# PSUM pools re-split for the projection and LRU phase, with gate weights loaded earlier and rope tables built later

A Trainium2 kernel in Tile, reviewed for correctness before it was run.

## The reference

~~~python
import math
import jax, jax.numpy as jnp
from jax import lax
import numpy as np
D_MODEL = 1024
BATCH = 1
SEQ = 1024
DEPTH = 1
MEM_LEN = 256
EPS = 1e-6
LRU_WIDTH = 512
LRU_BLOCKS = 8
LRU_BLOCK = LRU_WIDTH // LRU_BLOCKS
CONV_WIDTH = 4
LRU_C = 8.0
MLA_HEADS = 8
QK_NOPE = 64
QK_ROPE = 32
QK_HEAD = QK_NOPE + QK_ROPE
V_DIM = 64
Q_LORA = 256
KV_LORA = 128
MLA_WIDTH = MLA_HEADS * V_DIM
ROPE_THETA = 10000.0
Q_BLOCK = 128
MIX_WIDTH = LRU_WIDTH + MLA_WIDTH
OFF_Y = LRU_WIDTH
OFF_CQ = 2 * LRU_WIDTH
OFF_CKV = OFF_CQ + Q_LORA
OFF_KR = OFF_CKV + KV_LORA
IN_COLS = OFF_KR + QK_ROPE
MEM_HEADS = 4
MEM_HEAD_DIM = 128
MEM_WIDTH = MEM_HEADS * MEM_HEAD_DIM
D_FF = 2816
FFN_CONV = 3
kernel_name = "hybrid_rglru_mla_memxattn_convffn_encoder"
def rms_norm(x, g):
    xf = x.astype(jnp.float32)
    y = xf * lax.rsqrt(jnp.mean(xf * xf, axis=-1, keepdims=True) + EPS)
    return (y * g.astype(jnp.float32)).astype(x.dtype)
def depthwise_conv(x, w, b, left, right):
    S = x.shape[1]
    xp = jnp.pad(x, ((0, 0), (left, right), (0, 0)))
    out = xp[:, 0:S] * w[0] + b
    for k in range(1, w.shape[0]):
        out = out + xp[:, k:k + S] * w[k]
    return out
def rope_tables(positions):
    inv = ROPE_THETA ** (-jnp.arange(0, QK_ROPE, 2, dtype=jnp.float32) / QK_ROPE)
    ang = positions.astype(jnp.float32)[..., None] * inv
    return jnp.cos(ang), jnp.sin(ang)
def apply_rope(t, cos, sin):
    half = QK_ROPE // 2
    c = cos[:, :, None, :].astype(t.dtype)
    s = sin[:, :, None, :].astype(t.dtype)
    t1, t2 = t[..., :half], t[..., half:]
    return jnp.concatenate([t1 * c - t2 * s, t1 * s + t2 * c], axis=-1)
def block_diag(x, w):
    B_, S_, _ = x.shape
    xb = x.reshape(B_, S_, LRU_BLOCKS, LRU_BLOCK)
    return jnp.einsum('bsnc,ncd->bsnd', xb, w).reshape(B_, S_, LRU_WIDTH)
def rg_lru(x, w_a, b_a, w_i, b_i, lam, reverse):
    r = jax.nn.sigmoid((block_diag(x, w_a) + b_a).astype(jnp.float32))
    i = jax.nn.sigmoid((block_diag(x, w_i) + b_i).astype(jnp.float32))
    log_a = -LRU_C * r * jax.nn.softplus(-lam.astype(jnp.float32))
    a = jnp.exp(log_a)
    mult = jnp.sqrt(-jnp.expm1(2.0 * log_a))
    b = mult * (i * x.astype(jnp.float32))
    def combine(lhs, rhs):
        a_l, b_l = lhs
        a_r, b_r = rhs
        return a_l * a_r, a_r * b_l + b_r
    _, h = lax.associative_scan(combine, (a, b), reverse=reverse, axis=1)
    return h
def mla_attention(proj, cos, sin, q_a_norm, w_uq, kv_a_norm, w_ukv, q_norm, k_norm):
    B_, S_, _ = proj.shape
    c_q = rms_norm(proj[..., OFF_CQ:OFF_CKV], q_a_norm)
    c_kv = rms_norm(proj[..., OFF_CKV:OFF_KR], kv_a_norm)
    k_rope = proj[..., OFF_KR:IN_COLS]
    q = (c_q @ w_uq).reshape(B_, S_, MLA_HEADS, QK_HEAD)
    kv = (c_kv @ w_ukv).reshape(B_, S_, MLA_HEADS, QK_NOPE + V_DIM)
    k_nope, v = kv[..., :QK_NOPE], kv[..., QK_NOPE:]
    k_rope_h = jnp.broadcast_to(k_rope[:, :, None, :], (B_, S_, MLA_HEADS, QK_ROPE))
    k = jnp.concatenate([k_nope, k_rope_h], axis=-1)
    q = rms_norm(q, q_norm)
    k = rms_norm(k, k_norm)
    q = jnp.concatenate([q[..., :QK_NOPE], apply_rope(q[..., QK_NOPE:], cos, sin)], axis=-1)
    k = jnp.concatenate([k[..., :QK_NOPE], apply_rope(k[..., QK_NOPE:], cos, sin)], axis=-1)
    scale = QK_HEAD ** -0.5
    kh = k.transpose(0, 2, 1, 3)
    vh = v.transpose(0, 2, 1, 3)
    nb = S_ // Q_BLOCK
    qb = q.transpose(0, 2, 1, 3).reshape(B_, MLA_HEADS, nb, Q_BLOCK, QK_HEAD).transpose(2, 0, 1, 3, 4)
    def attend(q_blk):
        s = jnp.einsum('bhqd,bhkd->bhqk', q_blk, kh).astype(jnp.float32) * scale
        p = jax.nn.softmax(s, axis=-1)
        return jnp.einsum('bhqk,bhkd->bhqd', p.astype(vh.dtype), vh)
    o = lax.map(attend, qb)
    return o.transpose(1, 0, 3, 2, 4).reshape(B_, S_, MLA_WIDTH)
def memory_cross_attention(h, mem_n, w_q, w_kv, q_norm, k_norm, w_o):
    B_, S_, _ = h.shape
    M = mem_n.shape[1]
    q = (h @ w_q).reshape(B_, S_, MEM_HEADS, MEM_HEAD_DIM)
    kv = mem_n @ w_kv
    k = kv[..., :MEM_WIDTH].reshape(B_, M, MEM_HEADS, MEM_HEAD_DIM)
    v = kv[..., MEM_WIDTH:].reshape(B_, M, MEM_HEADS, MEM_HEAD_DIM)
    q = rms_norm(q, q_norm)
    k = rms_norm(k, k_norm)
    s = jnp.einsum('bqhd,bkhd->bhqk', q, k).astype(jnp.float32) * (MEM_HEAD_DIM ** -0.5)
    p = jax.nn.softmax(s, axis=-1)
    o = jnp.einsum('bhqk,bkhd->bqhd', p.astype(v.dtype), v).reshape(B_, S_, MEM_WIDTH)
    return o @ w_o
def hybrid_layer(x, mem, cos, sin, attn_norm, w_in, lru_conv_w, lru_conv_b, lru_w_a, lru_b_a,
                 lru_w_i, lru_b_i, lru_lambda, q_a_norm, w_uq, kv_a_norm, w_ukv, mla_q_norm,
                 mla_k_norm, lru_out_norm, mla_out_norm, w_out, mem_attn_norm, mem_norm, w_mem_q,
                 w_mem_kv, mem_q_norm, mem_k_norm, w_mem_o, ffn_norm, w_up, ffn_conv_w, ffn_conv_b,
                 w_down):
    h = rms_norm(x, attn_norm)
    proj = h @ w_in
    xr = proj[..., :OFF_Y]
    yg = proj[..., OFF_Y:OFF_CQ]
    xf = depthwise_conv(xr, lru_conv_w[0], lru_conv_b[0], CONV_WIDTH - 1, 0)
    xb = depthwise_conv(xr, lru_conv_w[1], lru_conv_b[1], 0, CONV_WIDTH - 1)
    hf = rg_lru(xf, lru_w_a[0], lru_b_a[0], lru_w_i[0], lru_b_i[0], lru_lambda[0], False)
    hb = rg_lru(xb, lru_w_a[1], lru_b_a[1], lru_w_i[1], lru_b_i[1], lru_lambda[1], True)
    lru_out = (hf + hb).astype(x.dtype) * jax.nn.gelu(yg)
    mla_out = mla_attention(proj, cos, sin, q_a_norm, w_uq, kv_a_norm, w_ukv, mla_q_norm, mla_k_norm)
    mixed = jnp.concatenate([rms_norm(lru_out, lru_out_norm), rms_norm(mla_out, mla_out_norm)], axis=-1)
    x = x + mixed @ w_out
    x = x + memory_cross_attention(rms_norm(x, mem_attn_norm), rms_norm(mem, mem_norm),
                                   w_mem_q, w_mem_kv, mem_q_norm, mem_k_norm, w_mem_o)
    gu = rms_norm(x, ffn_norm) @ w_up
    gu = depthwise_conv(gu, ffn_conv_w, ffn_conv_b, FFN_CONV // 2, FFN_CONV // 2)
    g, u = gu[..., :D_FF], gu[..., D_FF:]
    x = x + (jax.nn.silu(g) * u) @ w_down
    return x
def setup_inputs(seed: int = 0) -> dict:
    key = jax.random.key(seed)
    ks = iter(jax.random.split(key, 40))
    f32 = jnp.float32
    def w(shape, fan_in):
        return jax.random.normal(next(ks), (DEPTH,) + shape, f32) * (fan_in ** -0.5)
    def gain(shape):
        return 1.0 + 0.05 * jax.random.normal(next(ks), (DEPTH,) + shape, f32)
    def bias(shape):
        return 0.01 * jax.random.normal(next(ks), (DEPTH,) + shape, f32)
    x = jax.random.normal(next(ks), (BATCH, SEQ, D_MODEL), f32)
    mem = jax.random.normal(next(ks), (BATCH, MEM_LEN, D_MODEL), f32)
    positions = jnp.broadcast_to(jnp.arange(SEQ, dtype=jnp.int32)[None, :], (BATCH, SEQ))
    u = jax.random.uniform(next(ks), (DEPTH, 2, LRU_WIDTH), f32, 0.9, 0.999)
    s = u ** (1.0 / LRU_C)
    lru_lambda = jnp.log(s) - jnp.log1p(-s)
    return {
        "x": x,
        "mem": mem,
        "positions": positions,
        "attn_norm": gain((D_MODEL,)),
        "w_in": w((D_MODEL, IN_COLS), D_MODEL),
        "lru_conv_w": w((2, CONV_WIDTH, LRU_WIDTH), CONV_WIDTH),
        "lru_conv_b": bias((2, LRU_WIDTH)),
        "lru_w_a": w((2, LRU_BLOCKS, LRU_BLOCK, LRU_BLOCK), LRU_BLOCK),
        "lru_b_a": bias((2, LRU_WIDTH)),
        "lru_w_i": w((2, LRU_BLOCKS, LRU_BLOCK, LRU_BLOCK), LRU_BLOCK),
        "lru_b_i": bias((2, LRU_WIDTH)),
        "lru_lambda": lru_lambda,
        "q_a_norm": gain((Q_LORA,)),
        "w_uq": w((Q_LORA, MLA_HEADS * QK_HEAD), Q_LORA),
        "kv_a_norm": gain((KV_LORA,)),
        "w_ukv": w((KV_LORA, MLA_HEADS * (QK_NOPE + V_DIM)), KV_LORA),
        "mla_q_norm": gain((QK_HEAD,)),
        "mla_k_norm": gain((QK_HEAD,)),
        "lru_out_norm": gain((LRU_WIDTH,)),
        "mla_out_norm": gain((MLA_WIDTH,)),
        "w_out": w((MIX_WIDTH, D_MODEL), MIX_WIDTH),
        "mem_attn_norm": gain((D_MODEL,)),
        "mem_norm": gain((D_MODEL,)),
        "w_mem_q": w((D_MODEL, MEM_WIDTH), D_MODEL),
        "w_mem_kv": w((D_MODEL, 2 * MEM_WIDTH), D_MODEL),
        "mem_q_norm": gain((MEM_HEAD_DIM,)),
        "mem_k_norm": gain((MEM_HEAD_DIM,)),
        "w_mem_o": w((MEM_WIDTH, D_MODEL), MEM_WIDTH),
        "ffn_norm": gain((D_MODEL,)),
        "w_up": w((D_MODEL, 2 * D_FF), D_MODEL),
        "ffn_conv_w": w((FFN_CONV, 2 * D_FF), FFN_CONV),
        "ffn_conv_b": bias((2 * D_FF,)),
        "w_down": w((D_FF, D_MODEL), D_FF),
    }
def reference(x, mem, positions, attn_norm, w_in, lru_conv_w, lru_conv_b, lru_w_a, lru_b_a,
              lru_w_i, lru_b_i, lru_lambda, q_a_norm, w_uq, kv_a_norm, w_ukv, mla_q_norm,
              mla_k_norm, lru_out_norm, mla_out_norm, w_out, mem_attn_norm, mem_norm, w_mem_q,
              w_mem_kv, mem_q_norm, mem_k_norm, w_mem_o, ffn_norm, w_up, ffn_conv_w, ffn_conv_b,
              w_down):
    cos, sin = rope_tables(positions)
    for l in range(DEPTH):
        x = hybrid_layer(x, mem, cos, sin, attn_norm[l], w_in[l], lru_conv_w[l], lru_conv_b[l],
                         lru_w_a[l], lru_b_a[l], lru_w_i[l], lru_b_i[l], lru_lambda[l],
                         q_a_norm[l], w_uq[l], kv_a_norm[l], w_ukv[l], mla_q_norm[l],
                         mla_k_norm[l], lru_out_norm[l], mla_out_norm[l], w_out[l],
                         mem_attn_norm[l], mem_norm[l], w_mem_q[l], w_mem_kv[l], mem_q_norm[l],
                         mem_k_norm[l], w_mem_o[l], ffn_norm[l], w_up[l], ffn_conv_w[l],
                         ffn_conv_b[l], w_down[l])
    return x
_drawn_inputs = setup_inputs
def setup_inputs(seed=0):
    import zlib
    import numpy as np
    out = dict(_drawn_inputs(seed))
    spreads = {}
    factors = {'lru_b_a': 8.0,
     'lru_b_i': 8.0,
     'mem_attn_norm': 8.0,
     'mem_norm': 8.0,
     'mem_q_norm': 8.0,
     'mem_k_norm': 8.0,
     'ffn_conv_b': 50.74,
     'ffn_norm': 8.0}
    for name, (base, spread) in spreads.items():
        noise = np.random.default_rng([zlib.crc32(name.encode()), seed]).standard_normal(out[name].shape)
        drawn = base * np.exp(spread * noise) if base else spread * noise
        out[name] = __import__('jax').numpy.asarray(drawn.astype(out[name].dtype))
    for name, factor in factors.items():
        out[name] = (out[name] * factor).astype(out[name].dtype)
    return out
~~~

## The kernel before

This version passed the check below.

Parts that the change does not touch are left out, as marked.

~~~python
import math
from contextlib import ExitStack
import numpy as np
import concourse.bass as bass
import concourse.tile as tile
from concourse import mybir
from concourse.masks import make_identity
from concourse._compat import with_exitstack
F32 = mybir.dt.float32
F32R = mybir.dt.float32r
I32 = mybir.dt.int32
AF = mybir.ActivationFunctionType
ALU = mybir.AluOpType
AX = mybir.AxisListType
PSUM = bass.MemoryType.PSUM
S = 1024
D = 1024
P = 128
NT = S // P
KD = D // P
LRU = 512
NJ = LRU // P
HEADS = 8
NOPE = 64
ROPE = 32
HALF = ROPE // 2
QKH = NOPE + ROPE
VD = 64
QL = 256
KVL = 128
OFF_CQ = 2 * LRU
LAT = QL + KVL + ROPE
MEM = 256
MH = 4
MHD = 128
MW = MH * MHD
DFF = 2816
NF = DFF // P
EPS = 1e-6
INV_FREQ = [float.fromhex(v) for v in (
# ... lines 41 to 44 left out
def parts(c, bits, n):
    out = []
    for _ in range(n - 1):
        if c == 0.0:
            out.append(0.0)
            continue
        m, e = math.frexp(c)
        h = math.ldexp(round(math.ldexp(m, bits)), e - bits)
        out.append(h)
        c -= h
    out.append(float(np.float32(c)))
    return out
TWO_PI = 2.0 * math.pi
PI_HI = 6.28318530717958647692
TP = parts(PI_HI, 12, 3)
def wrapped(v):
    from decimal import Decimal, getcontext
    getcontext().prec = 60
    tp = Decimal("6.28318530717958647692528676655900576839433879875021164194989")
    r = Decimal(v) % tp
    return float(r - tp if r > tp / 2 else r)
C0 = parts(wrapped(4096), 12, 2)
C1 = parts(wrapped(4096 * 1024), 12, 2)
MAGIC = 12582912.0
@with_exitstack
def trunk_layer(ctx: ExitStack, tc: tile.TileContext, a: dict, out: bass.AP):
    nc = tc.nc
    act, dve, pool, pe = nc.scalar, nc.vector, nc.gpsimd, nc.tensor
    const = ctx.enter_context(tc.tile_pool(name="const", bufs=1))
    big = ctx.enter_context(tc.tile_pool(name="big", bufs=4, side="right", reuse_waits="tile"))
    psA = ExitStack()
    pb2 = psA.enter_context(tc.tile_pool(name="pb2", bufs=2, space=PSUM, reuse_waits="tile"))
    pb1 = psA.enter_context(tc.tile_pool(name="pb1", bufs=4, space=PSUM, reuse_waits="tile"))
    abcd = ExitStack()
    wp = abcd.enter_context(tc.tile_pool(name="wp", bufs=12, reuse_waits="tile"))
    lrs = ExitStack()
    lrup = lrs.enter_context(tc.tile_pool(name="lrup", bufs=1, reuse_waits="tile"))
    ident = const.tile([P, P], F32, name="ident")
    make_identity(nc, ident)
    ones = const.tile([P, 2], F32, name="ones")
    pool.memset(ones, 1.0)
    nhalf = const.tile([P, 16], F32, name="nhalf")
    pool.memset(nhalf, -0.5)
    def f(t):
        return t.bitcast(F32)
    def mm(ps, l, r, start, stop):
        return pe.matmul(ps, lhsT=l, rhs=r, start=start, stop=stop)
    def mm3(ps, lh, ll, rh, rl, start, stop):
        mm(ps, lh, rh, start, False)
        mm(ps, lh, rl, False, False)
        return mm(ps, ll, rh, False, stop)
    def wload(load):
        raw = wp.tile([P, 1024], F32, tag="raw", bufs=2, name="raw")
# ... lines 98 to 102 left out
    def wsplit(raw, n=1024, gains=None, eng="pool"):
        hi = wp.tile([P, 1024], F32R, tag="w", name="whi")
        lo = wp.tile([P, 1024], F32R, tag="w", name="wlo")
# ... lines 106 to 123 left out
    def pairs(raw, src):
        nc.sync.dma_start(raw.rearrange("p (k c) -> p k c", k=2), src.rearrange("(k p) c -> p k c", p=P))
    w_in = a["w_in"][0]
    def w_in_load(c0):
        def load(raw):
            nc.sync.dma_start(raw.rearrange("p (k c) -> p k c", k=KD),
                              w_in[:, c0:c0 + P].rearrange("(k p) c -> p k c", p=P))
        return wload(load)
    bcs = ExitStack()
    bc = bcs.enter_context(tc.tile_pool(name="bc", bufs=1, reuse_waits="tile"))
    ab = ExitStack()
    tp = ab.enter_context(tc.tile_pool(name="tp", bufs=2, reuse_waits="tile"))
    sm = ab.enter_context(tc.tile_pool(name="sm", bufs=2, reuse_waits="tile"))
    gba = tp.tile([P, D], F32, tag="xr", bufs=2, name="gba")
    xts = []
    for t in range(NT):
        xt = tp.tile([P, D], F32, tag=("xf", "xf", "th0", "th0", "th1", "th1", "th1", "a")[t],
                     bufs=4 if 4 <= t < 7 else 2, name="xt")
        nc.sync.dma_start(xt, a["x"][0, t * P:(t + 1) * P, :])
        xts.append(xt)
        if t == 0:
            nc.sync.dma_start(gba, a["attn_norm"][0].partition_broadcast(P))
        if t == 1:
            w_first = wsplit(w_in_load(0), eng="ad")
    w_second = w_in_load(P)
    hT = [[big.tile([P, KD, 512], F32R, tag="big", name=f"hT{h}{s}") for s in range(2)] for h in range(2)]
    scr = lrup.tile([P, NJ, S], F32, tag="lru", name="scr")
    for t in range(NT):
        xt = xts[t]
        ss = sm.tile([P, 1], F32, tag="ss", bufs=4, name="ss")
        act.activation(scr[:, t % 4, :], xt, AF.Square, accum_out=ss)
        rs = sm.tile([P, 1], F32, tag="rs", bufs=4, name="rs")
        rsqrt(rs, ss, D)
        if t < 5:
            dve.scalar_tensor_tensor(xt, xt, rs, gba, ALU.mult, ALU.mult)
        else:
            pool.tensor_mul(xt, xt, gba)
            dve.tensor_scalar(xt, xt, rs, None, ALU.mult)
        h, o = t // 4, (t % 4) * P
        for q in range(2):
            ps = pb1.tile([P, 512], F32, tag="b1", name="psx")
            for k in range(4):
                kk = q * 4 + k
                pe.transpose(ps[:, k * P:(k + 1) * P], xt[:, kk * P:(kk + 1) * P], ident)
            pv = ps.rearrange("p (k c) -> p k c", k=4)
            act.activation(hT[h][0][:, q * 4:q * 4 + 4, o:o + P], pv, AF.Copy)
            last_lo = dve.tensor_sub(hT[h][1][:, q * 4:q * 4 + 4, o:o + P], pv, f(hT[h][0])[:, q * 4:q * 4 + 4, o:o + P])
    RR = tp.tile([P, 6, P], F32, tag="xr", bufs=2, name="RR")
    R1, R2, R3 = RR[:, 0], RR[:, 1], RR[:, 2]
    pool.memset(R1, 0.0)
    rows = {}
    pos = [0]
    def addrows(name, ap, n, w=P):
        r = pos[0]
        rows[name] = r
        pos[0] += n
        nc.sync.dma_start(R1[r:r + n, :w], ap)
    addrows("conv_w", a["lru_conv_w"][0].rearrange("d k (j p) -> (d k j) p", p=P), 32)
    addrows("conv_b", a["lru_conv_b"][0].rearrange("d (j p) -> (d j) p", p=P), 8)
    addrows("b_a", a["lru_b_a"][0].rearrange("d (j p) -> (d j) p", p=P), 8)
    addrows("b_i", a["lru_b_i"][0].rearrange("d (j p) -> (d j) p", p=P), 8)
    addrows("lam", a["lru_lambda"][0].rearrange("d (j p) -> (d j) p", p=P), 8)
    addrows("mem_n", a["mem_norm"][0].rearrange("(j p) -> j p", p=P), 8)
    addrows("mema_n", a["mem_attn_norm"][0].rearrange("(j p) -> j p", p=P), 8)
    addrows("lru_g", a["lru_out_norm"][0].rearrange("(j p) -> j p", p=P), 4)
    addrows("mla_g", a["mla_out_norm"][0].rearrange("(j p) -> j p", p=P), 4)
    addrows("qa_g", a["q_a_norm"][0].rearrange("(j p) -> j p", p=P), 2)
    addrows("kva_g", a["kv_a_norm"], 1)
    addrows("mq_g", a["mem_q_norm"], 1)
    addrows("mk_g", a["mem_k_norm"], 1)
    addrows("q_g", a["mla_q_norm"], 1, QKH)
    addrows("k_g", a["mla_k_norm"], 1, QKH)
    pcols = const.tile([P, P], F32, name="pcols")
    pt = pb1.tile([P, 512], F32, tag="b1", name="ptp")
    pe.transpose(pt[:, :P], R1, ident)
    dve.tensor_copy(pcols, pt[:, :P])
    def col(name, i=0):
        r = rows[name] + i
        return pcols[:, r:r + 1]
    def cols(name, n):
        r = rows[name]
        return pcols[:, r:r + n]
    pool.memset(pcols[NOPE:QKH, rows["q_g"]:rows["q_g"] + 2], 1.0)
    kgs = const.tile([P, 1], F32, name="kgs")
    pool.tensor_scalar(kgs, pcols[:, rows["k_g"]:rows["k_g"] + 1], QKH ** -0.5, 0.0, ALU.mult, ALU.add)
    fcw = const.tile([P, 4 * 44], F32, name="fcw")
    fw = a["ffn_conv_w"][0].rearrange("k (j p) -> (k j) p", p=P)
    nc.sync.dma_start(R2[:88], fw[:88])
    nc.sync.dma_start(R3[:44], fw[88:])
    nc.sync.dma_start(R3[44:88], a["ffn_conv_b"][0].rearrange("(j p) -> j p", p=P))
    pt = pb1.tile([P, 512], F32, tag="b1", name="ptp2")
    pe.transpose(pt[:, :88], R2[:88], ident[:88, :88])
    pe.transpose(pt[:, 88:176], R3[:88], ident[:88, :88])
    dve.tensor_copy(fcw, pt[:, :176])
    fcv = fcw.rearrange("p (k j) -> p k j", k=4)
    pool.tensor_scalar(fcv[:, :, NF:], fcv[:, :, NF:], 0.5, 0.0, ALU.mult, ALU.add)
    posi, posf = RR[:NT, 3].bitcast(I32), RR[:NT, 4]
    nc.sync.dma_start(posi, a["positions"].rearrange("b (t p) -> (b t) p", p=P))
    with tc.issue_after(last_lo.ins):
        dve.tensor_copy(posf, posi)
    pt = pb1.tile([P, 512], F32, tag="b1", name="ptpos")
    pe.transpose(pt[:, :NT], posf, ident[:NT, :NT])
    posc = const.tile([P, NT], F32, name="posc")
    dve.tensor_copy(posc, pt[:, :NT])
    hb = const.tile([P, 16], F32, name="hb")
    pool.tensor_scalar(hb, cols("b_a", 16), 0.5, 0.0, ALU.mult, ALU.add)
    sp4 = const.tile([P, 16], F32, name="sp4")
    lam = cols("lam", 8)
    e8 = RR[:, 5, 0:8]
    y8 = RR[:, 5, 8:16]
    z8 = RR[:, 5, 16:24]
    w8 = RR[:, 5, 24:32]
    pool.tensor_scalar(z8, lam, -1.0, 0.0, ALU.mult, ALU.add)
    dve.tensor_tensor(z8, z8, lam, ALU.min)
    pool.memset(e8, math.e)
    pool.tensor_tensor(y8, e8, z8, ALU.pow)
    pool.tensor_scalar(z8, y8, 2.0, 1.0, ALU.add, ALU.mult)
    dve.reciprocal(z8, z8)
    pool.tensor_mul(z8, z8, y8)
    pool.tensor_mul(w8, z8, z8)
    pool.memset(e8, 1.0 / 15)
    for c in (13, 11, 9, 7, 5, 3, 1):
        pool.tensor_mul(e8, e8, w8)
        pool.tensor_scalar(e8, e8, 1.0 / c, 1.0, ALU.add, ALU.mult)
    pool.tensor_mul(e8, e8, z8)
    pool.tensor_scalar(y8, lam, -1.0, 0.0, ALU.mult, ALU.max)
    pool.tensor_scalar(e8, e8, 8.0, 0.0, ALU.mult, ALU.add)
    pool.tensor_scalar(y8, y8, 4.0, 0.0, ALU.mult, ALU.add)
    pool.tensor_add(sp4[:, :8], e8, y8)
    pool.tensor_scalar(sp4[:, 8:], sp4[:, :8], -1.0, 0.0, ALU.mult, ALU.add)
    sp2 = const.tile([P, 8], F32, name="sp2")
    pool.tensor_scalar(sp2, sp4[:, :8], 0.5, 0.0, ALU.mult, ALU.add)
    def in_proj(c0):
        if c0 == 0:
            hi, lo = w_first
        else:
            hi, lo = wsplit(w_second if c0 == P else w_in_load(c0))
        ps = pb2.tile([P, S], F32, tag="b2", name="psin")
        n = 256 if c0 == 0 else 512
        for c in range(0, S, n):
            h, o = c // 512, c % 512
            for k in range(KD):
                mm3(ps[:, c:c + n], hi[:, k * P:(k + 1) * P], lo[:, k * P:(k + 1) * P],
                    hT[h][0][:, k, o:o + n], hT[h][1][:, k, o:o + n], k == 0, k == KD - 1)
        return ps
    lru = lrup.tile([P, NJ, S], F32, tag="lru", name="lru")
    wg = {}
    def gate_unit(jj):
        w = wp.tile([P, 1024], F32, tag="w", name="wgate")
        pool.memset(w, 0.0)
        rv = w.rearrange("p (j d g c) -> p j d g c", j=2, d=2, g=2)
        for b in range(2):
            for gi, nm in enumerate(("lru_w_a", "lru_w_i")):
                for d in range(2):
                    nc.sync.dma_start(
                        rv[64 * b:64 * b + 64, :, d, gi, 64 * b:64 * b + 64],
                        a[nm][0, d].rearrange("(j b) p c -> b p j c", b=2)[b][:, 2 * jj:2 * jj + 2, :])
        wg[jj] = w
    ssl = const.tile([P, NT], F32, name="ssl")
    ssm = const.tile([P, NT], F32, name="ssm")
    krss = bc.tile([P, NT], F32, name="krss")
    rqC = bc.tile([P, NT, ROPE], F32, name="rqC")
    rqS = bc.tile([P, NT, ROPE], F32, name="rqS")
    krs = bc.tile([P, NT, ROPE], F32, name="krs")
    def group_rs(dst, sq):
        ps = pb1.tile([P, 512], F32, tag="b1", name="pss")
        for t in range(NT):
            pe.matmul(ps[:, 2 * t:2 * t + 2], lhsT=sq[:, t * P:(t + 1) * P], rhs=ones, start=True, stop=True)
        dve.tensor_copy(dst, ps[:, :2 * NT].rearrange("p (t two) -> p t two", two=2)[:, :, 0])
        rsqrt(dst, dst, LRU)
    def xr_stage(j):
        ps = in_proj(j * P)
        xfs = [tp.tile([P, S], F32, tag=("xf", "xr")[j % 2], bufs=2, name="xf") for _ in range(2)]
        cw = [[col("conv_w", (d * 4 + k) * 4 + j) for k in range(4)] for d in range(2)]
        for d in range(2):
            act.activation(xfs[d], ps, AF.Identity, bias=col("conv_b", d * 4 + j), scale=cw[d][3 - 3 * d])
        for n in range(1, 4):
            dve.scalar_tensor_tensor(xfs[0][:, n:], ps[:, :S - n], cw[0][3 - n], xfs[0][:, n:], ALU.mult, ALU.add)
        for n in range(1, 4):
            dve.scalar_tensor_tensor(xfs[1][:, :S - n], ps[:, n:], cw[1][n], xfs[1][:, :S - n], ALU.mult, ALU.add)
        return xfs
    def y_stage(j):
        ps = in_proj(LRU + j * P)
        y = lru[:, j, :]
        t = tp.tile([P, S], F32, tag="yt", bufs=1, name="yt")
        act.activation(t, ps, AF.Square, scale=math.sqrt(0.044715))
        dve.scalar_tensor_tensor(t, t, 1.0, ps, ALU.add, ALU.mult)
        act.activation(t, t, AF.Tanh, scale=math.sqrt(2.0 / math.pi))
        dve.scalar_tensor_tensor(y, t, 1.0, ps, ALU.add, ALU.mult)
    def lru_stage(j, xfs):
        hs = []
        for d in range(2):
            i = d * 4 + j
            xf = xfs[d]
            pss = []
            for h in range(2):
                for g in range(2):
                    ps = pb1.tile([P, 512], F32, tag="b1", name="psg")
                    wo = ((j % 2) * 4 + d * 2 + g) * P
                    sl = slice(h * 512, (h + 1) * 512)
                    mm(ps, wg[j // 2][:, wo:wo + P], xf[:, sl], True, True)
                    pss.append(ps)
            thr = tp.tile([P, S], F32, tag="th0", name="thr")
            thi = tp.tile([P, S], F32, tag="th1", bufs=4, name="thi")
# ... lines 328 to 331 left out
            av = tp.tile([P, S], F32, tag="a", name="av")
# ... lines 333 to 342 left out
            else:
                dve.tensor_tensor_scan(h[:, ::-1], av[:, ::-1], thi[:, ::-1], 0.0, ALU.mult, ALU.add)
            hs.append(h)
        dve.tensor_add(hs[0], hs[0], hs[1])
        y = lru[:, j, :]
        dve.scalar_tensor_tensor(y, hs[0], 0.5, y, ALU.mult, ALU.mult)
    wl_ = []
    def lat_units():
        for kk in range(4):
            def load(raw, kk=kk):
                nc.sync.dma_start(raw[:, :2 * LAT].rearrange("p (k c) -> p k c", k=2),
                                  w_in[kk * 2 * P:(kk + 1) * 2 * P, OFF_CQ:OFF_CQ + LAT].rearrange("(k p) c -> p k c", p=P))
            wl_.append(wunit(load, 2 * LAT))
    cns = sm.tile([P, NT, LAT], F32, tag="cns", bufs=1, name="cns")
    def latents(t):
        h, o = t // 4, (t % 4) * P
        ps = pb2.tile([P, S], F32, tag="b2", name="pslat")
# ... lines 360 to 366 left out
        s2 = sm.tile([P, 2], F32, tag="s2", name="s2")
# ... lines 368 to 374 left out
    def rotated(dst, src, tmp, i, t0, n, nh):
        C = rC[i][:, t0:t0 + n, :].unsqueeze(2).to_broadcast([P, n, nh, ROPE])
        for a_, b_ in ((0, HALF), (HALF, 0)):
            Sb = rS[i][:, t0:t0 + n, a_:a_ + HALF].unsqueeze(2).to_broadcast([P, n, nh, HALF])
            pool.tensor_tensor(tmp[:, :, :, a_:a_ + HALF], src[:, :, :, b_:b_ + HALF], Sb, ALU.mult)
        pool.tensor_tensor(dst, src, C, ALU.mult)
        pool.tensor_add(dst, dst, tmp)
    def rope_tables():
        rtt = tp.tile([P, 8, NT * HALF], F32, tag="yt", bufs=1, name="rtt")
        invf = rtt[:, 7, 64:64 + HALF]
        for i, v in enumerate(INV_FREQ):
            pool.memset(invf[:, i:i + 1], v)
        ang = rtt[:, 6]
# ... lines 388 to 419 left out
        grow = rtt[:, 7, :64].rearrange("p (a b) -> p a b", a=2)
        nc.sync.dma_start(grow[:, 0, :], a["mla_q_norm"][0, NOPE:QKH].partition_broadcast(P))
        nc.sync.dma_start(grow[:, 1, :], a["mla_k_norm"][0, NOPE:QKH].partition_broadcast(P))
        rC, rS = [], []
        for i in range(2):
            if i == 0:
                C, T = rqC, rqS
            else:
                C = krs
                T = sm.tile([P, NT, ROPE], F32, tag="rS", bufs=1, name="rS")
            c3 = v0.rearrange("p (t h) -> p t h", h=HALF)
            s3 = v1.rearrange("p (t h) -> p t h", h=HALF)
            g1 = grow[:, i:i + 1, 0:HALF].to_broadcast([P, NT, HALF])
            g2 = grow[:, i:i + 1, HALF:].to_broadcast([P, NT, HALF])
            dve.tensor_mul(C[:, :, :HALF], c3, g1)
            dve.tensor_mul(C[:, :, HALF:], c3, g2)
            dve.scalar_tensor_tensor(T[:, :, :HALF], s3, -1.0, g2, ALU.mult, ALU.mult)
            dve.tensor_mul(T[:, :, HALF:], s3, g1)
            rC.append(C)
            rS.append(T)
        return rC, rS
    xrs = {0: xr_stage(0)}
    xrs[1] = xr_stage(1)
    gate_unit(0)
    rC, rS = rope_tables()
    y_stage(0)
    lru_stage(0, xrs[0])
    xrs[2] = xr_stage(2)
    y_stage(1)
    gate_unit(1)
    lru_stage(1, xrs[1])
    xrs[3] = xr_stage(3)
    y_stage(2)
    lru_stage(2, xrs[2])
    y_stage(3)
    lru_stage(3, xrs[3])
    lat_units()
    for t in range(NT):
        latents(t)
    wuq = []
    for kk in range(2):
        def load(raw, kk=kk):
            nc.sync.dma_start(raw[:, :768], a["w_uq"][0, kk * P:(kk + 1) * P, :])
        wuq.append(wunit(load, 768, [col("qa_g", kk)]))
    wukv = wunit(lambda raw: nc.sync.dma_start(raw, a["w_ukv"][0]), 1024, [col("kva_g")])
    hp = [big.tile([P, 4096], F32, tag="big", name=f"hp{p}") for p in range(4)]
    hq = [t[:, :1536].rearrange("p (t h c) -> p t h c", t=NT, h=2) for t in hp]
    hkv = [t[:, 1536:3584].rearrange("p (t h c) -> p t h c", t=NT, h=2) for t in hp]
    rq, rk, rqk = {}, {}, {}
    half = NT // 2
    def inv_root(r, tmp):
        y, b = tmp
        dve.tensor_scalar(y.bitcast(I32), r.bitcast(I32), 1, None, ALU.logical_shift_right)
# ... lines 473 to 477 left out
    def head_stats(p, th, tmp):
        if th == 0:
            rqk[p] = bc.tile([P, 2, NT, 2], F32, tag="rqk", bufs=2, name="rqk")
# ... lines 481 to 511 left out
    def tp_tile(tag, bufs):
        return lambda shape, name: tp.tile(shape, F32, tag=tag, bufs=bufs, name=name)
    mT = [[wp.tile([P, 4, MEM], F32R, tag="w", name="mT") for _ in range(2)]
          for q in range(2)]
    def mem_rows(m):
        mr = tp.tile([P, D], F32, tag="xf", name="mr")
        nc.sync.dma_start(mr, a["mem"][0, m * P:(m + 1) * P, :])
        ss = sm.tile([P, 1], F32, tag="ss", bufs=4, name="ss")
        rs = sm.tile([P, 1], F32, tag="rs", bufs=4, name="rs")
        act.activation(tp.tile([P, D], F32, tag="th1", bufs=4, name="msq"), mr, AF.Square, accum_out=ss)
        rsqrt(rs, ss, D)
        dve.tensor_scalar(mr, mr, rs, None, ALU.mult)
        for q in range(2):
            ps = pb1.tile([P, 512], F32, tag="b1", name="psm")
# ... lines 526 to 532 left out
    for t in range(NT):
        cn = cns[:, t]
        pc = pb1.tile([P, 512], F32, tag="b1", name="psc")
        for i in range(3):
            pe.transpose(pc[:, i * P:(i + 1) * P], cn[:, i * P:(i + 1) * P], ident)
        chl = tp.tile([P, 2, 384], F32R, tag="xr", name="chl")
# ... lines 539 to 541 left out
        pk = pb2.tile([P, 2, 512], F32, tag="b2", name="pk")
# ... lines 543 to 547 left out
        pq = pb2.tile([P, 2, 512], F32, tag="b2", name="pq")
# ... lines 549 to 555 left out
        if t == 0:
            kraw = cns[:, :, QL + KVL:].unsqueeze(2)
            ktmp = tp.tile([P, NT, ROPE], F32, tag="yt", bufs=1, name="ktmp")
# ... lines 559 to 572 left out
    def mem_kv_half(n):
        pkv = [pb1.tile([P, 512], F32, tag="b1", name="pkv") for _ in range(2)]
        for kk in range(4):
            wh, wl = wunit(lambda raw: pairs(raw, a["w_mem_kv"][0, kk * 2 * P:(kk + 1) * 2 * P, n * 512:(n + 1) * 512]),
                           1024, [col("mem_n", 2 * kk), col("mem_n", 2 * kk + 1)], "ad")
            for k2 in range(2):
                k = kk * 2 + k2
                th, tl = mT[k // 4]
                c = k2 * 512
                for m in range(2):
                    with tc.issue_after(last_q.ins):
                        mm3(pkv[m], th[:, k % 4, m * P:(m + 1) * P], tl[:, k % 4, m * P:(m + 1) * P],
                            wh[:, c:c + 512], wl[:, c:c + 512], k == 0, k == KD - 1)
        for m in range(2):
            if n == 0:
                kvr.append(wp.tile([P, 1024], F32, tag="w", name="kvr"))
            act.activation(kvr[m][:, n * 512:(n + 1) * 512], pkv[m], AF.Copy)
    mem_kv_half(0)
    ab.close()
    cs = ExitStack()
    cp = cs.enter_context(tc.tile_pool(name="cp", bufs=2, reuse_waits="tile"))
    mix = {}
    mla_f = {}
    for tag, bufs, n in (("acc", 1, S), ("acct", 1, S), ("mo", 2, S), ("ot", 1, 4 * P), ("vt", 2, S)):
        cp.tile([P, n], F32, tag=tag, bufs=bufs, name=tag)
    def cp_tile(tag):
        return lambda shape, name: cp.tile(shape, F32, tag=tag, bufs=1, name=name)
    later = []
    def to_mix(name, srcs, fast=False):
        m = big.tile([P, 2, 2, S], F32R, tag="big", name=name)
        for i, s in enumerate(srcs):
            if fast:
                act.activation(m[:, 0, i, :], s, AF.Copy)
                dve.tensor_sub(m[:, 1, i, :], s, f(m)[:, 0, i, :])
            else:
                for c in chunks():
                    hi, lo = m[:, 0, i, c], m[:, 1, i, c]
                    later.append(lambda hi=hi, v=s[:, c]: pool.tensor_scalar(hi, v, 1.0, 0.0, ALU.mult, ALU.add))
                    later.append(lambda hi=hi, lo=lo, v=s[:, c]: pool.tensor_sub(lo, v, f(hi)))
        return m
    NQ = HEADS * NT
    vts, kTs, qTs, prs, pTs, pos_ = {}, {}, {}, {}, {}, {}
    def tr96(src, gcol, dst):
        ps = pb1.tile([P, 512], F32, tag="b1", name="ps96")
# ... lines 617 to 620 left out
    def prep_v(H):
        vt = cp.tile([P, NT, 2, VD], F32R, tag="vt", name="vt")
# ... lines 623 to 628 left out
    def prep_kn(H, th):
        p, hh = H // 2, H % 2
        sl = slice(th * half, (th + 1) * half)
        if th == 0:
            kns[H] = cp.tile([P, NT, QKH], F32, tag="kn", bufs=1, name="kn")
# ... lines 634 to 637 left out
    def prep_k(H, n):
        if n == 0:
            kTs[H] = cp.tile([QKH, 2, S], F32R, tag="kT", name="kT")
        tr96(kns[H][:, n * 4:n * 4 + 4], kgs[:QKH], kTs[H][:, :, n * 512:(n + 1) * 512])
    def prep_q(H, n):
        qTs[H, n] = cp.tile([QKH, 2, 512], F32R, tag="qT", name="qT")
        tr96(hq[H // 2][:, n * 4:n * 4 + 4, H % 2, :], col("q_g")[:QKH], qTs[H, n])
    def scores(s):
# ... lines 646 to 648 left out
        psS = pb2.tile([P, S], F32, tag="b2", name="psS")
# ... lines 650 to 652 left out
        st = cp.tile([P, 4], F32, tag="st", bufs=4, name="st")
# ... lines 654 to 656 left out
        pr = cp.tile([P, S], F32, tag="pr", bufs=3, name="pr")
# ... lines 658 to 662 left out
    def turn(s):
        qi = s % 2
        if qi == 0:
            pTs[s // 2] = [[wp.tile([P, 4, 2 * P], F32R, tag="w", name="pT") for _ in range(2)] for _ in range(2)]
        pr = prs.pop(s)
        for n in range(2):
            ps = pb1.tile([P, 512], F32, tag="b1", name="psT")
# ... lines 670 to 675 left out
    def values(u, part):
# ... lines 677 to 679 left out
        if part == 0:
            pos_[u] = pb1.tile([P, 512], F32, tag="b1", name="po")
# ... lines 682 to 688 left out
        if qq == 0 and hh == 0:
            mla_f[p] = cp.tile([P, S], F32, tag="mo", bufs=2, name="mo")
        mo = mla_f[p]
        ot = cp.tile([P, 2, 2 * P], F32, tag="ot", bufs=1, name="ot")[VD * hh:VD * hh + VD]
# ... lines 693 to 715 left out
    for s in range(NQ + 2):
# ... lines 717 to 721 left out
        if s >= 2:
            values((s - 2) // 2, s % 2)
        with tc.issue_after(scaled[min(s + 1, NQ - 1)].ins):
            for fn in later[:2]:
                fn()
# ... lines 727 to 744 left out
    mkv = lrup.tile([P, 4096], F32R, tag="lru", name="mkv")
    mkT = mkv[:, :2048].rearrange("p (s h m) -> p s h m", s=2, h=MH)
    mv = mkv[:, 2048:].rearrange("p (s m c) -> p s m c", s=2, m=2)
    cs.close()
    bcs.close()
    xp = ctx.enter_context(tc.tile_pool(name="xp", bufs=NT, side="right", reuse_waits="tile"))
    ds_ = ExitStack()
    dp = ds_.enter_context(tc.tile_pool(name="dp", bufs=1, reuse_waits="tile"))
    x2 = [xp.tile([P, D], F32, tag="x2", name=f"x2_{t}") for t in range(NT)]
    for t in range(NT):
        x2_load = nc.sync.dma_start(x2[t], a["x"][0, t * P:(t + 1) * P, :])
    def mixpart(k):
        m = mix[("lru0", "lru1", "mla0", "mla1")[k // 2]]
# ... lines 758 to 762 left out
    def out_proj(half, t, wo, groups=(0, 1), wide=False):
        for grp in groups:
            if wide:
                ps = pb2.tile([P, S], F32, tag="b2", name="psPw")[:, :512]
            else:
                ps = pb1.tile([P, 512], F32, tag="b1", name="psP")
# ... lines 769 to 776 left out
            r = (ssl, ssm)[grp][:, t:t + 1]
            added.append(dve.scalar_tensor_tensor(xs, ps, r, xs, ALU.mult, ALU.add))
    added = []
    last_rs = []
    def normed(src, gb):
        ns = dp.tile([P, 2], F32, tag="nss", bufs=2, name="nss")
        ss, rs = ns[:, 0:1], ns[:, 1:2]
        xs = dp.tile([P, D], F32, tag="xs", bufs=2, name="nxs")
        act.activation(xs, src, AF.Square, accum_out=ss)
        last_rs.append(rsqrt(rs, ss, D))
        if gb is None:
            dve.tensor_scalar(xs, src, rs, None, ALU.mult)
# ... lines 789 to 791 left out
    def turned(xs, dst, o):
        for q in range(2):
            ps = pb1.tile([P, 512], F32, tag="b1", name="psn")
# ... lines 795 to 802 left out
    def headnorm(ps):
        s4 = dp.tile([P, MH], F32, tag="s4", bufs=2, name="s4")
        qn = dp.tile([P, MW], F32, tag="qn", bufs=2, name="qn")
# ... lines 806 to 811 left out
    def headT(qn, g, dh, dl):
        pt = pb1.tile([P, 512], F32, tag="b1", name="pst")
# ... lines 814 to 819 left out
    for t in range(5):
        out_proj(0, t, wo, (0,), t < 2)
    with tc.issue_after(added[2].ins):
        group_rs(ssm, sacc["mla"])
    with tc.issue_after(x2_load.ins):
        wo += [w_out_unit(0, kk) for kk in range(2, 4)]
    for t in range(5, NT):
        out_proj(0, t, wo, (0,))
        out_proj(0, t - 5, wo, (1,))
    for t in range(NT - 5, NT):
        out_proj(0, t, wo, (1,))
    with tc.issue_after(x2_load.ins):
        wo = [w_out_unit(1, kk) for kk in range(4)]
    kn = []
    with tc.issue_after(added[-6].ins):
        for m in range(2):
            kn.append(headnorm(kvr[m][:, :512]))
            pool.tensor_scalar(mv[:, 0, m, :], kvr[m][:, 512:], 1.0, 0.0, ALU.mult, ALU.add)
            pool.tensor_sub(mv[:, 1, m, :], kvr[m][:, 512:], f(mv)[:, 0, m, :])
    mqg = const.tile([P, 1], F32, name="mqg")
    pool.tensor_scalar(mqg, col("mq_g"), MHD ** -0.5, 0.0, ALU.mult, ALU.add)
    wmq, wmo = [], []
    def wmq_unit(kk):
        wmq.append(wunit(lambda raw: pairs(raw, a["w_mem_q"][0, kk * 2 * P:(kk + 1) * 2 * P, :]), 1024,
                         [col("mema_n", 2 * kk), col("mema_n", 2 * kk + 1)], "ad"))
    def wmo_unit(kk):
        wmo.append(wunit(lambda raw: nc.sync.dma_start(raw, a["w_mem_o"][0, kk * P:(kk + 1) * P, :]), eng="ad"))
    nxs, hT2s, mqs, qTs2, prs2, pTs2, oTs = {}, {}, {}, {}, {}, {}, {}
    def m1a(t):
        nxs[t] = normed(x2[t], None)
    def m1b(t):
        if t % 2 == 0:
            hT2s[t // 2] = big.tile([P, 2, KD, 2 * P], F32R, tag="big", name="hT2")
        hT2, o = hT2s[t // 2], (t % 2) * P
        turned(nxs.pop(t), lambda q: (hT2[:, 0, q * 4:q * 4 + 4], hT2[:, 1, q * 4:q * 4 + 4]), o)
    def m1c(t):
        hT2, o = hT2s[t // 2], (t % 2) * P
        ps = pb1.tile([P, 512], F32, tag="b1", name="psq")
# ... lines 858 to 863 left out
    def m2a(t):
        qT2 = dp.tile([P, 2, MH, P], F32R, tag="qT2", name="qT2")
        headT(mqs.pop(t), mqg, qT2[:, 0], qT2[:, 1])
        psS = pb2.tile([P, MH, MEM], F32, tag="b2", name="psMS")
        for h in range(MH):
            mm3(psS[:, h, :], qT2[:, 0, h, :], qT2[:, 1, h, :], mkT[:, 0, h, :], mkT[:, 1, h, :], True, True)
        st = dp.tile([P, 3, MH], F32, tag="mst", bufs=2, name="mst")
        dve.tensor_reduce(st[:, 0, :], psS, AX.X, ALU.max, negate=True)
        pr = dp.tile([P, MH, MEM], F32, tag="pr", name="mpr")
# ... lines 873 to 879 left out
    def m2b(t):
        if t % 2 == 0:
            pTs2[t // 2] = big.tile([P, 2, 2, MH, 2 * P], F32R, tag="big", name="mpT")
        pT, o, pr = pTs2[t // 2], (t % 2) * P, prs2.pop(t)
        for m in range(2):
            ps = pb1.tile([P, 512], F32, tag="b1", name="psmT")
# ... lines 886 to 891 left out
    def m2c(u):
        pT = pTs2.pop(u)
        oT = dp.tile([P, 2, MH, 2 * P], F32R, tag="oT", bufs=2, name="oT")
        for hb_ in range(2):
            po = pb1.tile([P, 512], F32, tag="b1", name="pmo")
# ... lines 897 to 906 left out
    def memo(t):
        oT, o = oTs[t // 2], (t % 2) * P
        for half in range(2):
            ps = pb1.tile([P, 512], F32, tag="b1", name="psmo")
# ... lines 911 to 917 left out
    def m3(t):
        h = t // 4
        if t % 4 == 0:
            h3[h] = [big.tile([P, KD, 512], F32R, tag="big", name=f"h3{h}{s}") for s in range(2)]
# ... lines 922 to 963 left out
    gbf = dp.tile([P, D], F32, tag="qT2", name="gbf")
    nc.sync.dma_start(gbf, a["ffn_norm"][0].partition_broadcast(P))
    memo(1)
    m2c(2)
# ... lines 968 to 982 left out
    m3(7)
    ds_.close()
    lrs.close()
    dram = ctx.enter_context(tc.tile_pool(name="dram", bufs=1, space=bass.MemoryType.DRAM))
    fs = ExitStack()
    fp = fs.enter_context(tc.tile_pool(name="fp", bufs=1, reuse_waits="tile"))
    NH = NF // 2
    H0, H1 = slice(0, 512), slice(512, 1024)
    ADD, SUB = ALU.add, ALU.subtract
    A11, A21, A12, A22 = (0, H0), (0, H1), (1, H0), (1, H1)
    W11, W12, W21, W22 = (0, H0), (0, H1), (1, H0), (1, H1)
    PRODUCTS = [
# ... lines 995 to 1003 left out
    def up(i, first):
        gu = []
        for s in range(2):
            c0 = s * DFF + i * P
            def load(raw):
                nc.sync.dma_start(raw.rearrange("p (k c) -> p k c", k=KD),
                                  a["w_up"][0, :, c0:c0 + P].rearrange("(k p) c -> p k c", p=P))
            with tc.issue_after(last_rs[-6 + s if first else -1].ins):
                wh, wl = wunit(load)
            ps = pb2.tile([P, S], F32, tag="b2", name="psup")
            for h in range(2):
                for k in range(KD):
                    mm3(ps[:, h * 512:(h + 1) * 512], wh[:, k * P:(k + 1) * P], wl[:, k * P:(k + 1) * P],
                        h3[h][0][:, k, :], h3[h][1][:, k, :], k == 0, k == KD - 1)
            jj = s * NF + i
            g = fp.tile([P, S], F32, tag=("g", "u")[s], bufs=(1, 3)[s], name="gu")
            act.activation(g, ps, AF.Identity, bias=fcv[:, 3, jj:jj + 1], scale=fcv[:, 1, jj:jj + 1])
            dve.scalar_tensor_tensor(g[:, 1:], ps[:, :S - 1], fcv[:, 0, jj:jj + 1], g[:, 1:], ALU.mult, ALU.add)
            dve.scalar_tensor_tensor(g[:, :S - 1], ps[:, 1:], fcv[:, 2, jj:jj + 1], g[:, :S - 1], ALU.mult, ALU.add)
            gu.append(g)
        g, u = gu
        th = fp.tile([P, S], F32, tag="th", name="th")
# ... lines 1026 to 1029 left out
    def kept(key, name, src):
        d = dram.tile([P, 512], F32, tag=f"{name}{key}", name=f"{name}{key}")
        nc.sync.dma_start(d, src)
        return d
    def weight_sums(i):
        raws = [fp.tile([P, 1024], F32, tag="dr", bufs=3, name="rawd") for _ in range(2)]
        for h in range(2):
            nc.sync.dma_start(raws[h], a["w_down"][0, (i + h * NH) * P:(i + h * NH + 1) * P, :])
        for m, (_, w, _) in enumerate(PRODUCTS):
            if len(w) == 1:
                continue
            (h0, c0), op, (h1, c1) = w
            st = fp.tile([P, 512], F32, tag=f"ws{m}", name="ws")
            pool.tensor_tensor(st, raws[h0][:, c0], raws[h1][:, c1], op)
            wd[m, i] = kept(f"{m}_{i}", "wd", st)
    def act_sums(i, acts):
        for m, (x, _, _) in enumerate(PRODUCTS):
            if len(x) == 1:
                src = acts[x[0][0]][:, x[0][1]]
            else:
                (h0, c0), op, (h1, c1) = x
                src = fp.tile([P, 512], F32, tag=f"as{m}", name="as")
                dve.tensor_tensor(src, acts[h0][:, c0], acts[h1][:, c1], op)
            ad[m, i] = kept(f"{m}_{i}", "ad", src)
    def product(m):
        _, w, outs = PRODUCTS[m]
        if m % 2 == 0:
            ps = [pb1.tile([P, 512], F32, tag="b1", name="psdn") for _ in range(4)]
        else:
            ps = [t for _ in range(2) for t in (lambda q: (q[:, H0], q[:, H1]))(pb2.tile([P, S], F32, tag="b2", name="psdw"))]
        for i in range(NH):
            if i % 5 < 3:
                raw = fp.tile([P, 2, 512], F32, tag="dr", bufs=3, name="rawd")
            else:
                raw = wp.tile([P, 2, 512], F32, tag="raw", bufs=2, name="rawd")
            if len(w) == 1:
                r = i + w[0][0] * NH
                nc.sync.dma_start(raw[:, 1], a["w_down"][0, r * P:(r + 1) * P, w[0][1]])
            else:
                nc.sync.dma_start(raw[:, 1], wd[m, i])
            nc.sync.dma_start(raw[:, 0], ad[m, i])
            hi = wp.tile([P, 2, 512], F32R, tag="w", name="dhi")
            lo = wp.tile([P, 2, 512], F32R, tag="w", name="dlo")
# ... lines 1073 to 1077 left out
        for t in range(4):
            for (th, ch), op in outs:
# ... lines 1080 to 1083 left out
                if done[tt, ch] == TERMS[th, ch]:
                    nc.sync.dma_start(out[0, tt * P:(tt + 1) * P, (H0, H1)[ch]], xs)
    TERMS = {}
    for _, _, outs in PRODUCTS:
# ... lines 1088 to 1095 left out
    for m in range(len(PRODUCTS)):
        product(m)
    fs.close()
    abcd.close()
    psA.close()
_INS = ['x', 'mem', 'positions', 'attn_norm', 'w_in', 'lru_conv_w', 'lru_conv_b', 'lru_w_a', 'lru_b_a',
        'lru_w_i', 'lru_b_i', 'lru_lambda', 'q_a_norm', 'w_uq', 'kv_a_norm', 'w_ukv', 'mla_q_norm',
        'mla_k_norm', 'lru_out_norm', 'mla_out_norm', 'w_out', 'mem_attn_norm', 'mem_norm', 'w_mem_q',
        'w_mem_kv', 'mem_q_norm', 'mem_k_norm', 'w_mem_o', 'ffn_norm', 'w_up', 'ffn_conv_w', 'ffn_conv_b',
        'w_down']
def kernel(**inputs):
# ... lines 1107 to 1110 left out
    for name in _INS:
        arr = np.ascontiguousarray(inputs[name])
        arrays[f"in_{name}"] = arr
        args[name] = nc.dram_tensor(f"in_{name}", arr.shape, mybir.dt.from_np(arr.dtype), kind="ExternalInput").ap()
    out = nc.dram_tensor("out", (1, S, D), F32, kind="ExternalOutput").ap()
    with tile.TileContext(nc, schedule_with_timeline_sim=True) as tc:
        trunk_layer(tc, args, out)
    r = run_bass_kernel_spmd(nc, [arrays], core_ids=[0])
    return r.results[0]["out"]
~~~

## The change

The first phases get three two-bank PSUM accumulators and two single-bank ones, so that the tensor engine can run further ahead of the conv and gelu evacuations. Before the memory key/value projection the pools are closed and reopened in the old split of two and four. The first block-diagonal gate tile is zeroed and loaded early. The rope tables move behind the LRU stages, queued after the last conv on the vector engine, and the softplus scratch leaves `RR` so that its slot frees sooner.

~~~diff
--- before.py
+++ after.py
@@ -72,10 +72,11 @@
     act, dve, pool, pe = nc.scalar, nc.vector, nc.gpsimd, nc.tensor
     const = ctx.enter_context(tc.tile_pool(name="const", bufs=1))
     big = ctx.enter_context(tc.tile_pool(name="big", bufs=4, side="right", reuse_waits="tile"))
     psA = ExitStack()
-    pb2 = psA.enter_context(tc.tile_pool(name="pb2", bufs=2, space=PSUM, reuse_waits="tile"))
-    pb1 = psA.enter_context(tc.tile_pool(name="pb1", bufs=4, space=PSUM, reuse_waits="tile"))
+    psB = ExitStack()
+    pb2 = psB.enter_context(tc.tile_pool(name="pb2", bufs=3, space=PSUM, reuse_waits="tile"))
+    pb1 = psB.enter_context(tc.tile_pool(name="pb1", bufs=2, space=PSUM, reuse_waits="tile"))
     abcd = ExitStack()
     wp = abcd.enter_context(tc.tile_pool(name="wp", bufs=12, reuse_waits="tile"))
     lrs = ExitStack()
     lrup = lrs.enter_context(tc.tile_pool(name="lrup", bufs=1, reuse_waits="tile"))
@@ -145,8 +146,21 @@
             nc.sync.dma_start(gba, a["attn_norm"][0].partition_broadcast(P))
         if t == 1:
             w_first = wsplit(w_in_load(0), eng="ad")
     w_second = w_in_load(P)
+    wg = {}
+    def gate_zero(jj):
+        wg[jj] = wp.tile([P, 1024], F32, tag="w", name="wgate")
+        pool.memset(wg[jj], 0.0)
+    def gate_unit(jj):
+        rv = wg[jj].rearrange("p (j d g c) -> p j d g c", j=2, d=2, g=2)
+        for b in range(2):
+            for gi, nm in enumerate(("lru_w_a", "lru_w_i")):
+                for d in range(2):
+                    nc.sync.dma_start(
+                        rv[64 * b:64 * b + 64, :, d, gi, 64 * b:64 * b + 64],
+                        a[nm][0, d].rearrange("(j b) p c -> b p j c", b=2)[b][:, 2 * jj:2 * jj + 2, :])
+    gate_zero(0)
     hT = [[big.tile([P, KD, 512], F32R, tag="big", name=f"hT{h}{s}") for s in range(2)] for h in range(2)]
     scr = lrup.tile([P, NJ, S], F32, tag="lru", name="scr")
     for t in range(NT):
         xt = xts[t]
@@ -167,9 +181,9 @@
                 pe.transpose(ps[:, k * P:(k + 1) * P], xt[:, kk * P:(kk + 1) * P], ident)
             pv = ps.rearrange("p (k c) -> p k c", k=4)
             act.activation(hT[h][0][:, q * 4:q * 4 + 4, o:o + P], pv, AF.Copy)
             last_lo = dve.tensor_sub(hT[h][1][:, q * 4:q * 4 + 4, o:o + P], pv, f(hT[h][0])[:, q * 4:q * 4 + 4, o:o + P])
-    RR = tp.tile([P, 6, P], F32, tag="xr", bufs=2, name="RR")
+    RR = tp.tile([P, 5, P], F32, tag="xr", bufs=2, name="RR")
     R1, R2, R3 = RR[:, 0], RR[:, 1], RR[:, 2]
     pool.memset(R1, 0.0)
     rows = {}
     pos = [0]
@@ -192,8 +206,9 @@
     addrows("mq_g", a["mem_q_norm"], 1)
     addrows("mk_g", a["mem_k_norm"], 1)
     addrows("q_g", a["mla_q_norm"], 1, QKH)
     addrows("k_g", a["mla_k_norm"], 1, QKH)
+    gate_unit(0)
     pcols = const.tile([P, P], F32, name="pcols")
     pt = pb1.tile([P, 512], F32, tag="b1", name="ptp")
     pe.transpose(pt[:, :P], R1, ident)
     dve.tensor_copy(pcols, pt[:, :P])
@@ -228,12 +243,10 @@
     hb = const.tile([P, 16], F32, name="hb")
     pool.tensor_scalar(hb, cols("b_a", 16), 0.5, 0.0, ALU.mult, ALU.add)
     sp4 = const.tile([P, 16], F32, name="sp4")
     lam = cols("lam", 8)
-    e8 = RR[:, 5, 0:8]
-    y8 = RR[:, 5, 8:16]
-    z8 = RR[:, 5, 16:24]
-    w8 = RR[:, 5, 24:32]
+    spc = sm.tile([P, 4, 8], F32, tag="spc", bufs=1, name="spc")
+    e8, y8, z8, w8 = spc[:, 0], spc[:, 1], spc[:, 2], spc[:, 3]
     pool.tensor_scalar(z8, lam, -1.0, 0.0, ALU.mult, ALU.add)
     dve.tensor_tensor(z8, z8, lam, ALU.min)
     pool.memset(e8, math.e)
     pool.tensor_tensor(y8, e8, z8, ALU.pow)
@@ -266,20 +279,8 @@
                 mm3(ps[:, c:c + n], hi[:, k * P:(k + 1) * P], lo[:, k * P:(k + 1) * P],
                     hT[h][0][:, k, o:o + n], hT[h][1][:, k, o:o + n], k == 0, k == KD - 1)
         return ps
     lru = lrup.tile([P, NJ, S], F32, tag="lru", name="lru")
-    wg = {}
-    def gate_unit(jj):
-        w = wp.tile([P, 1024], F32, tag="w", name="wgate")
-        pool.memset(w, 0.0)
-        rv = w.rearrange("p (j d g c) -> p j d g c", j=2, d=2, g=2)
-        for b in range(2):
-            for gi, nm in enumerate(("lru_w_a", "lru_w_i")):
-                for d in range(2):
-                    nc.sync.dma_start(
-                        rv[64 * b:64 * b + 64, :, d, gi, 64 * b:64 * b + 64],
-                        a[nm][0, d].rearrange("(j b) p c -> b p j c", b=2)[b][:, 2 * jj:2 * jj + 2, :])
-        wg[jj] = w
     ssl = const.tile([P, NT], F32, name="ssl")
     ssm = const.tile([P, NT], F32, name="ssm")
     krss = bc.tile([P, NT], F32, name="krss")
     rqC = bc.tile([P, NT, ROPE], F32, name="rqC")
@@ -299,9 +300,10 @@
             act.activation(xfs[d], ps, AF.Identity, bias=col("conv_b", d * 4 + j), scale=cw[d][3 - 3 * d])
         for n in range(1, 4):
             dve.scalar_tensor_tensor(xfs[0][:, n:], ps[:, :S - n], cw[0][3 - n], xfs[0][:, n:], ALU.mult, ALU.add)
         for n in range(1, 4):
-            dve.scalar_tensor_tensor(xfs[1][:, :S - n], ps[:, n:], cw[1][n], xfs[1][:, :S - n], ALU.mult, ALU.add)
+            last_conv.append(dve.scalar_tensor_tensor(xfs[1][:, :S - n], ps[:, n:], cw[1][n], xfs[1][:, :S - n],
+                                                      ALU.mult, ALU.add))
         return xfs
     def y_stage(j):
         ps = in_proj(LRU + j * P)
         y = lru[:, j, :]
@@ -437,23 +439,25 @@
             dve.tensor_mul(T[:, :, HALF:], s3, g1)
             rC.append(C)
             rS.append(T)
         return rC, rS
+    last_conv = []
     xrs = {0: xr_stage(0)}
     xrs[1] = xr_stage(1)
-    gate_unit(0)
-    rC, rS = rope_tables()
     y_stage(0)
     lru_stage(0, xrs[0])
     xrs[2] = xr_stage(2)
     y_stage(1)
+    gate_zero(1)
     gate_unit(1)
     lru_stage(1, xrs[1])
     xrs[3] = xr_stage(3)
     y_stage(2)
     lru_stage(2, xrs[2])
     y_stage(3)
     lru_stage(3, xrs[3])
+    with tc.issue_after(last_conv[-1].ins):
+        rC, rS = rope_tables()
     lat_units()
     for t in range(NT):
         latents(t)
     wuq = []
@@ -586,8 +590,11 @@
         for m in range(2):
             if n == 0:
                 kvr.append(wp.tile([P, 1024], F32, tag="w", name="kvr"))
             act.activation(kvr[m][:, n * 512:(n + 1) * 512], pkv[m], AF.Copy)
+    psB.close()
+    pb2 = psA.enter_context(tc.tile_pool(name="pb2", bufs=2, space=PSUM, reuse_waits="tile"))
+    pb1 = psA.enter_context(tc.tile_pool(name="pb1", bufs=4, space=PSUM, reuse_waits="tile"))
     mem_kv_half(0)
     ab.close()
     cs = ExitStack()
     cp = cs.enter_context(tc.tile_pool(name="cp", bufs=2, reuse_waits="tile"))
~~~

## The check

The check is the build for the chip, then a run in the instruction-level simulator with its race detector on. The run must end, and the outputs must be finite and agree with the reference within bounds. The ways it can end:

A. it passes
B. a data race: two accesses to the same memory (SBUF, PSUM or DRAM) that nothing orders, a PSUM bank conflict among them
C. a semaphore race: a wait that different increments can meet, or an increment or clear that is not ordered with a wait and can change what the wait sees
D. deadlock or hang: instructions wait on each other for ever, whether the build finds the cycle, the simulator stops, or the run times out
E. NaN or inf turns up in an output or on the way
F. wrong values: finite, but they differ from the reference by more than the check allows
G. a read of memory that was never written or still holds another tile's data, or an access out of bounds
H. the build refuses the kernel: no space, an operand or instruction that the hardware rules do not allow, or a check of the builder such as low-precision accumulation
I. the chip stops the program with an error

## The review, before the run

**PSUM capacity.** In the first phase `pb2` takes 3 × 2 banks and `pb1` takes 2, which is 8. After `psB.close()` the split is 2 × 2 + 4 = 8. The old pools are closed before the new ones open, so the two sets never add up.

**Two `pb1` slots against four gate tiles.** This is the first deadlock suspect. `lru_stage` writes four `psg` tiles before the code reads any. A slot is taken at first write, so the third matmul waits until one of the first two tiles is released. Each tile is written by one `mm(ps, ..., True, True)`, and its reader should be a separate activation into a half of `thr` or `thi`; those four lines are not shown. Reading `pss[0]` needs only the first matmul and a `th0` slot. That slot depends on earlier LRU work, never on the third matmul. Any read order of the four drains, at the cost of some overlap.

The other early `pb1` users are `psx`, `ptp`, `ptp2`, `ptpos`, `pss`, `psm` and `psc`. Each needs one live tile at a time, and code order agrees with dependency order.

**Closing and reopening PSUM.** `pb1` and `pb2` are rebound in the enclosing function, so the nested functions see the new pools when called. `mem_kv_half(0)` runs after the rebinding. No visible `psB` tile is used after the close: `pc`, `pk` and `pq` belong to the loop above, and `last_q` is only an instruction handle.

The new `pb1` starts at bank 4, where the old third `pb2` slot (banks 4–5) lay, so two new tiles overlap one old tile. Tile tracks reuse by address, and the same pattern already works in SBUF from `tp`/`sm` to `cp`. Old work does not depend on new tiles, so no cycle arises. Close order across memory spaces was already not globally nested (`dram` outlives `abcd`).

**Gate weights.** `gate_zero(0)` memsets the whole tile, then `gate_unit(0)` DMAs the diagonal blocks, and Tile orders the overlapping writes. The full `[P, P]` slices read by the matmul are therefore initialised. `wg[0]` lives until `lru_stage(1)`. From `w_first` through `wg[1]`, the `w` tag sees 2+1+2+2+2+2+1 = 12 first writes for 12 slots, and the `in_proj` pairs free continually. `gate_zero(1)` and `gate_unit(1)` stay where the old call stood.

**Rope tables.** `rtt` shares `yt` with `bufs=1`. It is now first written after the `y_stage(3)` scratch and before `ktmp`, which is consistent. `rC` and `rS` are needed only by `rotated`, whose calls follow. `posc` sits in `const` and stays alive. `issue_after(last_conv[-1].ins)` points backwards to the conv of `xr_stage(3)`, so it adds no cycle. `last_conv = []` precedes the first `xr_stage` call.

**`RR` and `spc`.** Indices 0 to 4 are the only ones left in use, with `posi` at 3 and `posf` at 4, so five rows suffice. `z8`, `e8`, `y8` and `w8` are each written before being read, in disjoint rows.

**SBUF space.** This place deserves the least trust. `spc` adds 128 B per partition, and shrinking `RR` returns nothing because the `xr` slot stays 4096 B. The visible tiles, each padded to 32 B, come to:

- const 2144
- `big` 65536
- `wp` 57344
- `lrup` 16384
- `bc` 3360
- `tp` 13 × 4096 = 53248
- `sm` 14656 + 128

The sum is 212800. The Trainium skill's SBUF page gives 224 KiB less 16 KiB of descriptor scratch, which is 212992. That leaves at most 192 B. It fits, unless hidden lines allocate another small tag.

**Numerics.** No arithmetic changes. The conv instruction is only recorded, and accumulation groups and start flags are the same.

Chances: A 0.82, B 0.02, C 0.01, D 0.05, E 0.01, F 0.02, G 0.01, H 0.05, I 0.01.

Forecast: A

## The result

The version passed the check. It also gave the right result on a Trainium2 chip.

## Why

The check passed and the chip result was right, so the changed parts fit, end and agree with the reference within the check's bounds. No variant with a part left out was run, so every slip below is reasoning from the code.

**PSUM split.** The first split is `pb2` with `bufs=3` at two banks each and `pb1` with `bufs=2` at one bank: 8 of 8. The second is 2 × 2 + 4 × 1, again 8. `psB.close()` stands before the second pair of `enter_context` lines, so the two pairs never add up. Opening the new pair first would have asked for 16 banks (not run).

**Two `b1` slots under four gate tiles.** In one `d` trip of `lru_stage` the code makes four `psg` tiles and fills `pss` before the left-out lines that read them. Tiles 0 and 1 hold the two slots, and the matmul into tile 2 waits. In code order the holder's reader comes after the waiter. The wait ends because that reader, on the review's reading of the left-out lines, needs only its own `mm(ps, ..., True, True)` and a `thr` or `thi` slot, and ready work may be scheduled ahead. A design in which releasing tile 0 and releasing tile 1 both needed tile 2, for example one instruction that reads all three, would have closed a cycle (not run).

**The switch of pools.** `pb1` and `pb2` are rebound in the function that encloses `tr96`, `scores`, `turn` and the rest, so later calls find the new pools. Capturing a pool as a default argument of a helper defined before the close, such as `mem_kv_half`, would have kept the closed one (not run). If pools are placed in the order they are opened, new `pb1` slots lie over banks of the old third `pb2` slot. The last visible old users, `pc`, `pk` and `pq`, belong to the loop before the close. The race detector found no unordered access across the switch.

**Gate tile.** `pool.memset(wg[jj], 0.0)` writes the whole tile and `gate_unit` then fills only diagonal blocks. The order between them is an overlap that Tile tracks. Without the memset, the `[P, P]` operand of the gate matmul would include bytes that the tile never wrote. Taking the slot early holds one of the 12 `w` slots for longer. The code makes 12 first writes up to and including `wg[1]`, and `w_first` can be released after the first projection.

**`RR` and `spc`.** `gba` and `RR` take the two `xr` slots, and the two `xf` tiles of `xr_stage(1)` take them next. `RR` can now be released after the transposes and the `posf` reads, since the softplus scratch sits in `spc`. Rows 0 to 4 are the only ones used, so `[P, 5, P]` suffices. Keeping a use of `RR[:, 5]` would have been out of bounds.

**Rope tables.** `rtt` uses tag `yt` with `bufs=1`. Its place is after the scratch of `y_stage(3)` and before `ktmp`, which agrees with data order: `rC` and `rS` are read by `rotated`. The edge `tc.issue_after(last_conv[-1].ins)` points to an instruction already traced, in `xr_stage(3)`. The later call still precedes the `t == 0` branch of the loop over `cns[:, t]`, where `kraw` and `ktmp` are set up; the calls of `rotated` themselves are in left-out lines.

**Space.** The visible tiles sum to 212800 B per partition in the first phase, against about 208 KiB. The build accepted it. The exact margin is not settled, since left-out lines could hold further tags.

**Not settled.** The evidence does not show which banks the pools received, the order of the gate drains, or whether the new split saves any time.

## On a chip

The Trainium skill's PSUM page says that two engines on one bank and quadrant at once raise an error and may spoil data. The check counts an unordered bank conflict as a race, and the version passed it. The reported right result on a Trainium2 chip agrees with that for the run made; it does not show other timings.

## The review in hindsight

The forecast of A was right. The deciding step was the slot count in `lru_stage`: "Reading `pss[0]` needs only the first matmul and a `th0` slot." It turns two slots for four tiles from a deadlock into lost overlap, although the reader lines are left out. The SBUF sum also did real work: it reached 212800 B and a margin of at most 192 B, which explains why 128 B for `spc` could fit.

One step rests on less than its wording suggests. "Tile tracks reuse by address, and the same pattern already works in SBUF from `tp`/`sm` to `cp`" carries a precedent in SBUF over to PSUM. No printed line shows how a closed PSUM pool hands its banks on, and "banks 4–5" assumes that pools are placed in opening order. The result supports the conclusion, not that placement.

## What to carry to other kernels

When a pool's `bufs` drops below the number of tiles that a loop fills before reading any, check that each tile can be read and released without a later tile of that tag. When pools are closed and reopened mid-kernel, count banks for each phase, list the last user before the close, and check that helper functions look the pool up when called. When scratch moves to a tag of its own, sum the whole partition again against the 208 KiB that the Trainium skill's SBUF page leaves usable.
